# A change to a kernel

A Trainium2 kernel in raw Bass. Each change is traced through the code before it is run; then its result is given, and at the end why.

## The inputs

From the reference program:

~~~python
D_MODEL = 1024
BATCH = 1
SEQ = 256
DEPTH = 2
GRID_W = 64
CTX_LEN = 256
N_MIXERS = 4
N_MOD = 9
BLOCK_Q = 128
ROPE_BASE = 10000.0
EPS = 1e-6
NEG_INF = -1e30
D_FF = 2816
GQA_HEADS = 16
GQA_KV_HEADS = 4
GQA_HEAD_DIM = 64
GQA_WINDOW = 128
DIFF_HEADS = 8
DIFF_HEAD_DIM = 64
HGRN_HEADS = 8
HGRN_KEY_DIM = 128
HGRN_VAL_DIM = D_MODEL // HGRN_HEADS
HGRN_CHUNK = 64
MLA_HEADS = 16
MLA_Q_LORA = 256
MLA_KV_LORA = 256
MLA_NOPE = 64
MLA_ROPE = 32
MLA_V_DIM = 64
RET_HEADS = 4
RET_DK = 128
RET_DV = 128
RET_CHUNK = 128
RET_THETA = 10000.0
DIL_HEADS = 8
DIL_DH = 64
DIL_PATTERNS = ((128, 1), (512, 4), (2048, 16))
DIL_BLOCK = 128
ROPE_THETA = 500000.0
ROT_DIM = DIL_DH // 4
GLA_HEADS = 4
GLA_DK = (D_MODEL // 2) // GLA_HEADS
GLA_DV = D_MODEL // GLA_HEADS
GLA_LOWRANK = 16
GLA_TAU = 16.0
GLA_CHUNK = 64
FFN_HIDDEN = 2816
EVEN_IN = sum(EVEN_SIZES)
EVEN_MIX = RET_HEADS * RET_DV + DIL_HEADS * DIL_DH
GLA_IN = sum(GLA_SIZES)
GLA_MIX = GLA_HEADS * GLA_DV
def setup_inputs(seed=0):
    out = dict(first_inputs(seed))
    for name, value in second_inputs(seed + 1).items():
        if name != "x":
            out[name + "_2"] = value
    return out
def setup_inputs(seed=0):
    import zlib
    import numpy as np
    out = dict(_drawn_inputs(seed))
    spreads = {}
    factors = {'gqa_sinks': 8.0, 'diff_subln_w': 2.794, 'gla_b_a_2': 2.782}
    for name, (base, spread) in spreads.items():
        noise = np.random.default_rng([zlib.crc32(name.encode()), seed]).standard_normal(out[name].shape)
        drawn = base * np.exp(spread * noise) if base else spread * noise
        out[name] = jnp.asarray(drawn.astype(out[name].dtype))
    for name, factor in factors.items():
        out[name] = (out[name] * factor).astype(out[name].dtype)
    return out
~~~

## The kernel

This version passes the check below. Parts that the changes do not touch are left out, as marked.

~~~python
import math
from contextlib import ExitStack
import numpy as np
import concourse.bass as bass
from concourse import mybir
F32 = mybir.dt.float32
F32R = mybir.dt.float32r
U32 = mybir.dt.uint32
ACTF = mybir.ActivationFunctionType
ALU = mybir.AluOpType
AX = mybir.AxisListType
P = 128
S = 256
D = 1024
DT = D // P
FF = 2816
FT = FF // P
KH = FT // 2
NMOD = 9
EPS = 1e-6
NEG = -1e30
H_GQA, KV_GQA, HD = 16, 4, 64
H_DIFF = 8
# ... lines 24 to 31 stand in the diff
    for base in range(0, P, period):
        for block in range(0, dim, 2 * half):
            for j in range(half):
# ... lines 35 to 38 left out
def rope_angles(kind):
    pos = np.arange(S, dtype=np.float32)
    if kind == "axial":
        inv = (10000.0 ** (-np.arange(0, 32, 2, dtype=np.float32) / 32)).astype(np.float32)
        row, col = np.floor(pos / 64), pos % 64
        ang = np.concatenate([row[:, None] * inv, row[:, None] * inv, col[:, None] * inv, col[:, None] * inv], -1)
        return np.tile(ang, (1, 2)).T
    if kind == "ret":
# ... lines 47 to 56 left out
    for kind in ("axial", "ret", "dil"):
# ... lines 58 to 85 left out
    return {k: np.ascontiguousarray(v.astype(v.dtype if v.dtype == np.uint32 else np.float32)) for k, v in c.items()}
COLS = {"norm_w": 48, "final_norm_w": 8, "ada_b": 144, "pre2": 16, "mix2": 16, "post2": 16, "final2": 8,
        "subln": 1, "sinks": 16}
# ... lines 89 to 97 stand in the diff
    with ctx:
        def sem(name):
            return ctx.enter_context(nc.semaphore(name))
        def sb(name, shape, dt=F32, stack=ctx):
            return stack.enter_context(nc.sbuf_tensor(name, shape, dt))
        xT = sb("xT", [P, DT, 2 * S])
        XH = sb("XH", [P, DT, 2 * S], F32R)
        XL = sb("XL", [P, DT, 2 * S], F32R)
        raw = sb("raw", [P, 4, KH, P])
        WH = sb("WH", [P, 4, KH, P], F32R)
        WL = sb("WL", [P, 4, KH, P], F32R)
        mods = sb("mods", [P, 2 * ADA_TILES, 2])
        scaleA = sb("scaleA", [P, 2, 3, DT, 2])
        gates = sb("gates", [P, 2, 3, DT, 2])
        halves = sb("halves", [P, 2, DT])
        cols = sb("cols", [P, N_COLS])
        csil = sb("csil", [P, DT, 2])
        ones_d = sb("ones_d", [P, P])
        ones_e = sb("ones_e", [P, P])
        ones_1 = sb("ones_1", [P, P])
        ident = sb("ident", [P, P])
        sq = sb("sq", [P, 2, 2 * S])
# ... lines 120 to 124 left out
        token = sb("token", [P, 16])
        def arena(*specs):
            stack = ExitStack()
# ... lines 128 to 134 stand in the diff
        rope_t = lambda n: [(f"{n}_cos", [P, S], F32), (f"{n}_sin", [P, S], F32), (f"{n}_rot", [P, P], F32)]
        (g_proj, g_ks, g_vn, g_o, g_mask, g_swap, g_rt, g_nsink, g_cos, g_sin, g_rot, *g_att) = arena(
            ("g_proj", [P, 12, 2 * S], F32), ("g_ks", [P, 2, 2 * S], F32), ("g_vn", [P, 4, 256], F32),
            ("g_o", [P, 4, 1024], F32), ("g_mask", [P, 2, 512], F32), ("g_swap", [P, P], F32), ("g_rt", [P, 2, S], F32),
            ("g_nsink", [P, 16], F32), *rope_t("g"), *att_tiles("g"))
        (d_q, d_kv, d_vn, d_o, d_ss, d_rt, d_lam, d_lw, d_zero, d_cos, d_sin, d_rot, *d_att) = arena(
# ... lines 141 to 143 left out
        (r_proj, r_vn, r_o, l_o, r_rt, r_mask, r_dmask, r_sm, r_cos, r_sin, r_rot, l_cos, l_sin, l_rot, *l_att) = arena(
# ... lines 145 to 147 left out
        (a_proj, a_vn, a_kn, a_o, a_la, a_zm, a_b, a_el, a_st, a_sm, a_sum, a_mask, a_low, a_w2, a_ba,
         a_wr, a_wh, a_wl) = arena(
# ... lines 150 to 154 left out
            ("a_wr", [P, DT, P], F32), ("a_wh", [P, DT, P], F32R), ("a_wl", [P, DT, P], F32R))
        a_eb = a_zm[:, :, :].rearrange("p a (h n) -> p (a h) n", h=2)
        a_en = a_b
# ... lines 158 to 168 stand in the diff
        piece_done = sem("piece_done")
        act_bank = sem("act_bank")
        dve_bank = sem("dve_bank")
# ... lines 172 to 174 left out
        sq_ready = sem("sq_ready")
        sq_sum = sem("sq_sum")
# ... lines 177 to 179 left out
        n_low = sem("n_low")
# ... lines 181 to 185 left out
        def rows(w):
            return w.rearrange("(k p) n -> p k n", p=P)
        gemms = []
        state = {"p0": 0, "e0": 0, "r0": 0, "norms": 0, "hid": 0, "split": 0}
        steps = []
        def add(g):
# ... lines 192 to 195 left out
            else:
                state["e0"] += g.iters
            gemms.append(g)
            steps.append(("gemm", g))
            return g
        def x_in(k, t):
# ... lines 202 to 204 left out
        def norm(t, weight, shift=None, mode="split"):
            n = dict(i=state["norms"], t=t, weight=weight, shift=shift, mode=mode, h0=state["split"],
                     last=gemms[-1] if gemms and steps[-1][0] != "norm" else None)
            state["norms"] += 1
            state["split"] += DT if mode == "split" else 0
            steps.append(("norm", n))
            return n
        def ada_norm(l, n, t):
            return norm(t, lambda k, half: scaleA[:, l, n, k, half:half + 1],
                        lambda k, half: mods[:, l * ADA_TILES + 3 * n * DT + k, half:half + 1])
# ... lines 215 to 224 stand in the diff
            steps.append(("ffn_end", None))
        def proj(n, w, iters, t, dst, col0=0):
            w = rows(w)
            return add(Gemm("proj", iters, DT, t, lambda i, b: w[:, :, bass.ds(i * 512 + (col0 + P * b), P)],
                            x_in, lambda k: (n_low, n["h0"] + k + 1), dst=dst))
        def out_proj(w, t, ready, gate):
            w = rows(w)
            return add(Gemm("res", 2, DT, t, lambda i, b: w[:, :, bass.ds(i * 512 + P * b, P)],
                            x_in, ready, gate=gate))
        gate1 = lambda l, n: (lambda d, half: gates[:, l, n, bass.ds(d, 1), half:half + 1].rearrange("p o h -> p (o h)"))
        gate2 = lambda n: (lambda d, half: halves[:, n, bass.ds(d, 1)])
        mix_out = [sem(f"mix_out{m}") for m in range(4)]
        dil_out = sem("dil_out")
# ... lines 238 to 256 stand in the diff
            ffn(n, S, gate2(0), A["ffn_pre_w_gate_2"][l], A["ffn_pre_w_up_2"][l], A["ffn_pre_w_down_2"][l])
            n = plain_norm("mix2", l)
            if l == 0:
                mixer(2, n, [(A["ab_w_in_2"][0], 7, S, r_proj, 0)], A["ab_w_out_2"][0], S, gate2(1))
            else:
                mixer(3, n, [(A["gla_w_in_2"][0], 6, S, a_proj, 0)], A["gla_w_out_2"][0], S, gate2(1))
            n = plain_norm("post2", l)
            ffn(n, S, gate2(0), A["ffn_post_w_gate_2"][l], A["ffn_post_w_up_2"][l], A["ffn_post_w_down_2"][l])
        plain_norm("final2", 0, "out")
        following = {id(g): nxt for g, nxt in zip(gemms, gemms[1:] + [None])}
        def res_tile(g, i, b):
            return i * 2 + b // 2 if g.k == KH else i * 4 + b
# ... lines 269 to 304 left out
        class Att:
            def __init__(self, name, jobs, tiles, cols_o, onat, sink=False, x0=0, out=None, squares=None):
                self.jobs, (self.s, self.p, self.pt, self.small) = jobs, tiles
                self.cols, self.sink, self.onat, self.x0, self.squares = cols_o, sink, onat, x0, squares
                self.scores = sem(f"{name}_scores")
                self.max = sem(f"{name}_max")
                self.exp = sem(f"{name}_exp")
                self.norm = sem(f"{name}_norm")
                self.turned = sem(f"{name}_turned")
                self.pt_ready = sem(f"{name}_pt_ready")
                self.o_done = sem(f"{name}_o_done")
                self.o_read = sem(f"{name}_o_read")
                self.o_turned = sem(f"{name}_o_turned")
                self.o_high = sem(f"{name}_o_high")
                self.o_free = out
                self.squared = sem(f"{name}_squared")
# ... lines 321 to 363 left out
        class HeadNorm:
            def __init__(self, name, data, chunks, joined, centre, gate, x0, out, scale=None):
                self.data, self.chunks, self.joined, self.centre = data, chunks, joined, centre
                self.gate, self.x0, self.out, self.scale = gate, x0, out, scale
                self.mean = sem(f"{name}_mean")
                self.centred = sem(f"{name}_centred")
                self.squared = sem(f"{name}_squared")
                self.var = sem(f"{name}_var")
                self.root = sem(f"{name}_root")
                self.gated = sem(f"{name}_gated")
                self.high = sem(f"{name}_high")
                self.sig = sem(f"{name}_sig")
# ... lines 376 to 384 left out
        for kind, what in steps:
            if kind == "gemm":
                seen = what
            if kind == "mix":
                last_proj[what] = seen
# ... lines 390 to 397 left out
            total += 16 * len(consts[m])
            tables_at[m] = total
        turn_before_mix = {0: 2, 1: 5, 2: 8, 3: 11}
# ... lines 401 to 416 stand in the diff
                    for b in range(4):
                        if g.p0 > 0 or not isinstance(i, int):
                            sp.wait_ge(split_done, 4 * it + (b - 3))
                        sp.dma_start(raw[:, b, 0:g.k, :], g.src(i, b)).then_inc(raw_ready[b], 16)
                load(0)
                with sp.Fori(1, g.iters) as i:
                    load(i)
        @block.gpsimd
        def _(pool):
            pool.dma_start(cols[:, :], A["cols"]).then_inc(in_loaded, 16)
# ... lines 427 to 433 stand in the diff
                        pool.wait_ge(gs["zero"], 1)
                        pool.dma_start(a_wr[:, :, 0:GLA_R], rows(A["gla_w_in_2"][0])[:, :, 3072:3072 + GLA_R]).then_inc(tables, 16)
                    else:
# ... lines 437 to 461 stand in the diff
                down = g.k == KH
                if g.kind == "res":
                    out = bank[4 + (b // 2 if down else b % 2)]
                    if not down or a == 0:
                        r = g.r0 + (2 * i + b // 2 if down else 4 * i + b)
                        pe.wait_ge(res_done, r + 1)
                else:
                    out = bank[b]
                    pe.wait_ge(dve_bank if a else act_bank, 2 * (g.e0 + i) + (1 + b // 2))
                for k in range(g.k):
                    kk = k + (KH * a if down else 0)
                    if first and (b < 2 if down else b == 0):
                        pe.wait_ge(*g.ready(kk))
                    high, low = g.rhs(kk, g.t)
                    start = k == 0 and (a == 0 or not down)
                    stop = k == g.k - 1 and (a == 1 or not down)
                    o = out[:, 0:g.t]
                    nc.tensor.matmul(o, WH[:, b, k, :], high, start=start, stop=False)
                    nc.tensor.matmul(o, WH[:, b, k, :], low, start=False, stop=False)
                    last = nc.tensor.matmul(o, WL[:, b, k, :], high, start=False, stop=stop)
                last.then_inc(piece_done, 1)
# ... lines 483 to 489 stand in the diff
                for k in range(DT):
                    pe.wait_ge(sq_ready, DT * n["i"] + k + 1)
                    nc.tensor.matmul(bank[6][:, 0:n["t"]], ones_d[:, :], sq[:, k % 2, 0:n["t"]], start=(k == 0),
                                     stop=(k == DT - 1)).then_inc(sq_sum, 1)
            def banks_free(g):
                pe.wait_ge(act_bank, 2 * (g.e0 + g.iters) + 2)
                pe.wait_ge(dve_bank, 2 * (g.e0 + g.iters) + 2)
                pe.wait_ge(res_done, g.r0 + 2)
            def rotate(m):
                for n, (src, tile, rot, _, _) in enumerate(ropes[m]):
                    if n >= 4:
                        pe.wait_ge(rot_read[m], n - 3)
                    nc.tensor.matmul(bank[n % 4][:, 0:S], rot[:, :], src[:, tile, 0:S], start=True,
# ... lines 503 to 582 left out
            def mix1():
# ... lines 584 to 593 left out
                for h in range(H_DIFF):
                    pe.wait_ge(dif_scaled, 1 + h // 4)
                    for t in range(2):
                        c0 = (h % 2) * S + t * P
# ... lines 598 to 624 left out
            def mix3():
# ... lines 626 to 639 left out
                for h in range(H_GLA):
                    for t in range(2):
                        c0 = (h % 2) * S + t * P
# ... lines 643 to 652 left out
                for h in range(H_GLA):
# ... lines 654 to 673 left out
                    for e in range(2):
# ... lines 675 to 678 left out
                        for n in range(1, 4):
                            c0 = e * 256 + n * 64
                            last = nc.tensor.matmul(o[:, c0:c0 + 64], a_st[:, h % 2, n - 1, e * P:(e + 1) * P],
# ... lines 682 to 686 left out
            for kind, what in steps:
                if kind == "gemm":
                    gemm(what)
                elif kind == "norm":
                    norm_sums(what)
                elif kind == "mix":
                    mixes[what]()
        @block.scalar
        def _(act):
            count = [0]
            def link(ins):
                count[0] += 1
                ins.then_inc(act_self, 1)
                act.wait_ge(act_self, count[0])
            act.wait_ge(in_loaded, 64)
            nc.scalar.activation(csil[:, :, :], csil[:, :, :], ACTF.Silu).then_inc(csil_ready, 1)
            def high(g, i, b):
                q = g.p0 + 4 * i + b
                act.wait_ge(raw_ready[b], (g.p0 // 4 + i) * 16 + 16)
                if g.p0 > 0 or not isinstance(i, int):
                    act.wait_ge(piece_done, q - 3)
# ... lines 708 to 710 left out
            def body(g, i, ahead):
                q = g.p0 + 4 * i
                t = g.t
                for b in range(4):
                    if g.kind == "up" and b % 2 == 0:
                        act.wait_ge(piece_done, q + (b + 1))
                        nc.scalar.activation(sg[:, b // 2, 0:t], bank[b][:, 0:t], ACTF.Silu).then_inc(act_bank, 1)
                    if g.kind == "proj" and b % 2 == 0:
                        act.wait_ge(piece_done, q + (b + 1))
                        nc.scalar.activation(g.dst[:, bass.ds(i * 4 + b, 1), 0:t], bank[b][:, 0:t].rearrange("p (o n) -> p o n", o=1),
                                             ACTF.Copy).then_inc(act_bank, 1)
                    if g.kind == "up" and b == 2:
                        hidden(g, i, 0)
                    if ahead:
                        high(*ahead, b)
                    if g.kind == "up" and b == 3:
                        hidden(g, i, 1)
            def hidden(g, i, half):
                f = 2 * i + half
                act.wait_ge(dve_bank, 2 * (g.e0 + i) + (3 + half))
                nc.scalar.activation(HH[:, bass.ds(f, 1), 0:g.t], hf[:, half:half + 1, 0:g.t], ACTF.Copy).then_inc(hid_high, 1)
            def gemm(g):
# ... lines 733 to 738 left out
                nxt = following[id(g)]
                body(g, g.iters - 1, (nxt, 0) if nxt else None)
            def norm_act(n):
                t = n["t"]
                for k in range(DT):
                    if n["last"]:
                        act.wait_ge(res_done, x_ready(n, k))
                    if k == 0 and not n["last"] and n["i"] > 0:
                        act.wait_ge(n_mul, DT * n["i"])
                    if k >= 2 or n["i"] > 0:
                        act.wait_ge(sq_sum, DT * n["i"] + k - 1)
                    nc.scalar.activation(sq[:, k % 2, 0:t], xT[:, k, 0:t], ACTF.Square).then_inc(sq_ready, 1)
                act.wait_ge(sq_sum, DT * n["i"] + DT)
                nc.scalar.activation(rstd[:, 0:t], bank[6][:, 0:t], ACTF.Sqrt, bias=eps[:, 0:1]).then_inc(n_root, 1)
                if n["mode"] != "split":
                    return
                for k in range(DT):
                    act.wait_ge(n_mul, DT * n["i"] + k + 1)
# ... lines 757 to 763 left out
            def store_v(m):
                for n, (_, dst) in enumerate(v_groups(m)):
                    act.wait_ge(v_turned[m], n + 1)
                    nc.scalar.activation(dst, bank[6 + n % 2][:, :].rearrange("p (g n) -> p g n", g=4), ACTF.Copy).then_inc(v_stored[m], 1)
            def attention(a):
                jobs, n = a.jobs, len(a.jobs)
                for s in range(n + 6):
# ... lines 771 to 792 left out
                    if a.squares is None and s >= 6 and jobs[s - 6]["last"]:
                        o = jobs[s - 6]["o"]
                        act.wait_ge(a.o_turned, o + 1)
                        nc.scalar.activation(XH[:, a.x0 + o, 0:a.cols], bank[1 + 2 * (o % 2)][:, 0:a.cols], ACTF.Copy).then_inc(a.o_high, 1)
            def head_norm(h):
                for c in range(h.chunks):
                    d = h.data[:, 2 * c:2 * c + 2, :]
                    dst = sq[:, c % 2, :].rearrange("p (e n) -> p e n", e=2)
# ... lines 801 to 804 left out
                    nc.scalar.activation(dst, d, ACTF.Square).then_inc(h.squared, 1)
                    if h.gate:
                        src, t0 = h.gate
                        if c >= 2:
                            act.wait_ge(h.gated, c - 1)
                        nc.scalar.activation(sg[:, c % 2, :].rearrange("p (e n) -> p e n", e=2),
                                             src[:, t0 + 2 * c:t0 + 2 * c + 2, :], ACTF.Silu).then_inc(h.sig, 1)
                    act.wait_ge(h.var, c + 1)
                    nc.scalar.activation(tn[:, c % 2, :].rearrange("p (e n) -> p e n", e=2), stat_of(h, 2 + c % 2), ACTF.Sqrt,
                                         bias=eps[:, 0:1]).then_inc(h.root, 1)
# ... lines 815 to 817 left out
            def mix0():
                act.wait_ge(act_bank, 2 * (last_proj[0].e0 + last_proj[0].iters) + 2)
# ... lines 820 to 824 left out
            def mix1():
# ... lines 826 to 830 left out
                nc.scalar.activation(d_ss[:, :], d_ss[:, :], ACTF.Sqrt, scale=1.0 / P, bias=eps[:, 0:1]).then_inc(dif_root, 1)
# ... lines 832 to 842 left out
            def mix3():
# ... lines 844 to 848 left out
                nc.scalar.activation(a_la[:, :, :], a_la[:, :, :], ACTF.Ln, bias=ones_1[:, 0:1]).then_inc(gs["ln"], 1)
# ... lines 850 to 865 left out
            for kind, what in steps:
                if kind == "gemm":
                    gemm(what)
                elif kind == "norm":
                    norm_act(what)
# ... lines 871 to 877 stand in the diff
            act.wait_ge(out_done, 16)
        @block.vector
        def _(dve):
            count = [0]
            def link(ins):
                count[0] += 1
                ins.then_inc(dve_self, 1)
                dve.wait_ge(dve_self, count[0])
            turns = [0]
            def release():
                turns[0] += 1
                nc.vector.memset(token[:, turns[0]:turns[0] + 1], 0.0).then_inc(arena_free, 1)
            nc.vector.memset(ones_d[:, :], 1.0 / D)
            nc.vector.memset(ones_1[:, :], 1.0)
            nc.vector.memset(eps[:, :], EPS).then_inc(hid_low, 2)
            nc.vector.memset(ones_e[:, :], 1.0 / P)
            nc.vector.memset(halves[:, 0, :], 0.5).then_inc(dve_bank, 2)
            nc.vector.memset(halves[:, 1, :], 1.0).then_inc(res_done, 2)
            nc.vector.memset(token[:, 0:1], 0.0).then_inc(act_bank, 2)
            def low(g, i, b):
# ... lines 898 to 923 stand in the diff
            def body(g, i, ahead):
                q, t = g.p0 + 4 * i, g.t
                down = g.k == KH
                for b in range(4):
                    if g.kind == "up":
                        half = b // 2
                        if b % 2:
                            dve.wait_ge(piece_done, q + (b + 1))
                            dve.wait_ge(act_bank, 2 * (g.e0 + i) + (3 + half))
                            dve.wait_ge(hid_low, 2 * i + (g.hid0 + half + 1))
                            nc.vector.tensor_tensor(hf[:, half, 0:t], sg[:, half, 0:t], bank[b][:, 0:t], ALU.mult).then_inc(dve_bank, 1)
                    if g.kind == "proj" and b % 2:
                        dve.wait_ge(piece_done, q + (b + 1))
                        nc.vector.tensor_copy(g.dst[:, bass.ds(i * 4 + b, 1), 0:t],
                                              bank[b][:, 0:t].rearrange("p (o n) -> p o n", o=1)).then_inc(dve_bank, 1)
                    if g.kind == "res" and (b % 2 or not down):
                        dve.wait_ge(piece_done, q + (b + 1))
                        d = res_tile(g, i, b)
                        src = bank[4 + (b // 2 if down else b % 2)]
                        for half in range(t // S):
                            cs = slice(half * S, half * S + S)
                            x = xT[:, bass.ds(d, 1), cs]
                            last = nc.vector.scalar_tensor_tensor(
                                out=x, in0=src[:, cs].rearrange("p (o n) -> p o n", o=1), scalar=g.gate(d, half), in1=x,
                                op0=ALU.mult, op1=ALU.add)
                        last.then_inc(res_done, 1)
                    if g.kind == "up" and b == 2:
                        hidden_low(g, i, 0)
                    if ahead:
                        low(*ahead, b)
                    if g.kind == "up" and b == 3:
                        hidden_low(g, i, 1)
            def hidden_low(g, i, half):
                f = 2 * i + half
                dve.wait_ge(hid_high, g.hid0 + f + 1)
# ... lines 959 to 968 stand in the diff
                link(nc.vector.reciprocal(rstd[:, 0:t], rstd[:, 0:t]))
                def scaled(k):
                    if n["mode"] == "split" and k >= 2:
                        dve.wait_ge(n_low, n["h0"] + k - 1)
                    for half in range(t // S):
                        cs = slice(half * S, half * S + S)
                        dst = tn[:, k % 2, cs] if n["mode"] == "split" else xT[:, k, cs]
                        last = nc.vector.scalar_tensor_tensor(out=dst, in0=xT[:, k, cs], scalar=n["weight"](k, half),
                                                              in1=rstd[:, cs], op0=ALU.mult, op1=ALU.mult)
                    last.then_inc(n_mul, 1)
                def rest(k):
                    dve.wait_ge(n_high, n["h0"] + k + 1)
                    if n["shift"]:
                        for half in range(t // S):
                            cs = slice(half * S, half * S + S)
                            last = nc.vector.scalar_tensor_tensor(
                                out=XL[:, k, cs], in0=tn[:, k % 2, cs], scalar=n["shift"](k, half),
                                in1=XH[:, k, cs].bitcast(F32), op0=ALU.add, op1=ALU.subtract)
                    else:
                        last = nc.vector.tensor_tensor(XL[:, k, 0:t], tn[:, k % 2, 0:t], XH[:, k, 0:t].bitcast(F32), ALU.subtract)
                    last.then_inc(n_low, 1)
# ... lines 990 to 998 left out
            def rotate(m):
                tmp = rope_tmp[m]
                dve.wait_ge(tables, tables_at[m])
                for n, (src, tile, _, cos, sin) in enumerate(ropes[m]):
# ... lines 1003 to 1006 left out
                    nc.vector.tensor_tensor(tmp[:, n % 2, :], bank[n % 4][:, 0:S], sin[:, :], ALU.mult).then_inc(rot_read[m], 1)
                    link(nc.vector.tensor_tensor(x, x, cos[:, :], ALU.mult))
                    nc.vector.tensor_tensor(x, x, tmp[:, n % 2, :], ALU.add).then_inc(roped[m], 1)
            def attention(a):
                jobs, n = a.jobs, len(a.jobs)
                for s in range(n + 7):
                    if 1 <= s <= n:
# ... lines 1014 to 1019 left out
                        else:
# ... lines 1021 to 1024 left out
                            nc.vector.scalar_tensor_tensor(out=a.p[:, (s - 1) % 2, 0:nk], in0=a.logits(s - 1, 1), scalar=sm[:, 5:6],
                                                           in1=a.logits(s - 1, 0), op0=ALU.mult, op1=ALU.add).then_inc(a.norm, 1)
                    if 4 <= s < n + 4:
# ... lines 1028 to 1030 left out
                        nc.vector.tensor_scalar(a.onat[:, j["t"], j["c0"]:j["c0"] + j["width"]], bank[6 + (s - 4) % 2][:, 0:j["width"]],
                                                sm[:, 6:7], None, ALU.mult).then_inc(a.o_read, 1)
                    if s < n:
# ... lines 1034 to 1039 left out
                        for m in range(nm):
# ... lines 1041 to 1044 left out
                            if a.sink:
                                nc.vector.tensor_scalar(sm[:, 0:1], sm[:, 6:7], -HD ** -0.5, g_nsink[:, j["head"]:j["head"] + 1],
                                                        ALU.mult, ALU.min).then_inc(a.max, 1)
                            else:
                                nc.vector.tensor_scalar(sm[:, m:m + 1], sm[:, 6 + m:7 + m], -HD ** -0.5, None, ALU.mult).then_inc(a.max, 1)
                    if a.squares is None and s >= 7 and jobs[s - 7]["last"]:
                        o = jobs[s - 7]["o"]
                        dve.wait_ge(a.o_high, o + 1)
                        nc.vector.tensor_tensor(XL[:, a.x0 + o, 0:a.cols], bank[1 + 2 * (o % 2)][:, 0:a.cols],
                                                XH[:, a.x0 + o, 0:a.cols].bitcast(F32), ALU.subtract).then_inc(a.o_free, 1)
            def head_norm(h):
                for c in range(h.chunks):
# ... lines 1057 to 1063 left out
                    if h.gate:
                        link(nc.vector.tensor_tensor(d, d, r, ALU.mult))
                        dve.wait_ge(h.sig, c + 1)
                        nc.vector.tensor_tensor(d, d, sg[:, c % 2, :].rearrange("p (e n) -> p e n", e=2), ALU.mult).then_inc(h.gated, 1)
                    else:
                        nc.vector.scalar_tensor_tensor(out=d, in0=d, scalar=h.scale[:, 0:1], in1=r, op0=ALU.mult,
                                                       op1=ALU.mult).then_inc(h.gated, 1)
# ... lines 1071 to 1078 left out
            def mix1():
                dve.wait_ge(tables, tables_at[1])
                lp = d_lam[:, :].rearrange("p (a b) -> p a b", b=2)
                nc.vector.tensor_tensor(d_lw[0:64, 8:10], lp[:, :, 0], lp[:, :, 1], ALU.mult).then_inc(lam_prod, 1)
# ... lines 1083 to 1092 left out
                for half in range(2):
                    o = d_o[:, :, half * 512:half * 512 + 512].rearrange("p t (h n) -> p t h n", h=4)
                    inv = d_ss[:, :].rearrange("p (t h o) -> p t h o", t=2, o=1)[:, :, 4 * half:4 * half + 4, :]
                    nc.vector.tensor_tensor(o, o, inv.to_broadcast([P, 2, 4, P]), ALU.mult).then_inc(dif_scaled, 1)
                for i in range(4):
                    dve.wait_ge(dif_high, i + 1)
                    nc.vector.scalar_tensor_tensor(
                        out=XL[:, 2 * i:2 * i + 2, 0:S], in0=bank[i][:, :].rearrange("p (e n) -> p e n", e=2), scalar=d_lw[:, 0:1],
                        in1=XH[:, 2 * i:2 * i + 2, 0:S].bitcast(F32), op0=ALU.mult, op1=ALU.subtract).then_inc(mix_out[1], 2)
            def mix2():
                rotate(2)
                for h in range(H_RET):
# ... lines 1105 to 1107 left out
                    nc.vector.tensor_tensor(r_sm[:, h % 2, :], bank[h % 2][:, 0:384], r_mask[:, h, :], ALU.mult).then_inc(ret_masked, 1)
                head_norm(hn[2])
                attention(dil)
            def mix3():
# ... lines 1112 to 1130 left out
                nc.vector.tensor_tensor(e3, b3[:, :, GLA_C - 1:GLA_C].to_broadcast([P, 16, GLA_C]), b3, ALU.subtract).then_inc(gs["bd"], 1)
                q, k = a_proj[:, 0:4, :], a_proj[:, 4:8, :]
                dve.wait_ge(gs["eb"], 1)
                nc.vector.scalar_tensor_tensor(out=q, in0=q, scalar=P ** -0.5, in1=a_eb[:, :, :], op0=ALU.mult, op1=ALU.mult).then_inc(gs["qt"], 1)
                dve.wait_ge(gs["el"], 1)
                nc.vector.tensor_tensor(a_el[:, :, :], k, a_el[:, :, :], ALU.mult).then_inc(gs["ko"], 1)
                dve.wait_ge(gs["eb"], 2)
                dve.wait_ge(gs["ko"], 1)
                nc.vector.tensor_tensor(k, k, a_en[:, :, :], ALU.mult).then_inc(gs["kt"], 1)
                for h in range(H_GLA):
# ... lines 1141 to 1144 left out
                    for n in range(3):
# ... lines 1146 to 1148 left out
                        else:
                            dve.wait_ge(gs["st"], 3 * h + n)
                            c0 = n * GLA_C + GLA_C - 1
                            nc.vector.scalar_tensor_tensor(out=a_st[:, h % 2, n, :], in0=a_st[:, h % 2, n - 1, :],
                                                           scalar=a_eb[:, h, c0:c0 + 1], in1=bank[2 + n][:, 0:256],
                                                           op0=ALU.mult, op1=ALU.add).then_inc(gs["st"], 1)
                head_norm(hn[3])
            mixes = [mix0, mix1, mix2, mix3]
            for kind, what in steps:
                if kind == "gemm":
                    if what.kind == "proj" and what is last_proj[3]:
                        nc.vector.memset(a_wr[:, :, :], 0.0).then_inc(gs["zero"], 1)
                    gemm(what)
                elif kind == "norm":
                    norm_dve(what)
# ... lines 1164 to 1170 stand in the diff
          "ffn_post_w_gate_2", "ffn_post_w_up_2", "ffn_post_w_down_2"]
def kernel(**inputs):
    import concourse.bacc as bacc
    from concourse.bass_utils import run_bass_kernel_spmd as run
    def col(a):
# ... lines 1176 to 1178 left out
    packed = {"norm_w": col(inputs["norm_w"]), "final_norm_w": col(inputs["final_norm_w"]), "ada_b": col(inputs["ada_b"]),
              "pre2": col(inputs["ffn_pre_norm_2"]), "mix2": col(inputs["mix_norm_2"]), "post2": col(inputs["ffn_post_norm_2"]),
              "final2": col(inputs["final_norm_2"]), "subln": col(inputs["diff_subln_w"]),
              "sinks": np.broadcast_to(np.asarray(inputs["gqa_sinks"]).reshape(1, -1), (P, H_GQA))}
    arrays["cols"] = np.ascontiguousarray(np.concatenate([packed[n] for n in COLS], 1))
    arrays["c_cols"] = np.ascontiguousarray(np.stack([col(inputs["c"]), col(inputs["c_ctx"])], 2))
# ... lines 1185 to 1189 left out
    A = {n: nc.dram_tensor(f"in_{n}", a.shape, mybir.dt.from_np(a.dtype), kind="ExternalInput").ap() for n, a in arrays.items()}
    A["out"] = nc.dram_tensor("out_T", (D, S), F32, kind="ExternalOutput").ap()
# ... lines 1192 to 1194 left out
~~~

## The check

Each version is built for the chip and then run in the instruction-level simulator with its race detector on. The run must end, and the outputs must be finite and agree with the reference within bounds. A version can fail by a data race, a semaphore race, a deadlock, NaN or inf, wrong values, a read of memory that it has not written, or a refusal by the build. The simulator fills memory that was never written with NaN and refuses most reads of bytes that still belong to an earlier tile. The race detector takes semaphore waits and drains, with what follows from them, as order. Queue order serves between TensorE's matmuls and transposes, except in the row-tile case below; on another engine it does not order a compute instruction's write after an earlier compute instruction's read, whatever the distance. It also counts as data races, when nothing orders them, two engines on one PSUM bank and 32-partition quadrant, reads included; two matmuls from different row tiles of one tiling mode into one bank and quadrant; and two Pool instructions in which different Q7 cores both read or both write the same 16 partitions, the cores being counted from each operand's start partition. A wait on an engine's compute instruction covers its earlier compute instructions. Most reads of SBUF or PSUM bytes last written under another tensor's name are refused, padding included.

## Change 1, to the kernel above

~~~diff
--- before.py
+++ after.py
@@ -24,8 +24,7 @@
 LAMBDA_INIT = 0.8 - 0.6 * math.exp(-0.3 * 1)
 H_RET, H_DIL = 4, 8
 H_GLA, GLA_DV, GLA_C, GLA_R = 4, 256, 64, 16
-ADA_SLOTS = 6
-ADA_UNITS = 2 * NMOD * D // 256
+ADA_FIRST = 16
 ADA_TILES = NMOD * DT
 def rope_rotation(dim, half, period):
     r = np.zeros((P, P), np.float32)
@@ -89,9 +88,11 @@
 COL_AT = dict(zip(COLS, np.cumsum([0] + list(COLS.values()))[:-1].tolist()))
 N_COLS = sum(COLS.values())
 class Gemm:
-    def __init__(self, kind, iters, k, t, src, rhs, ready, dst=None, gate=None, hid0=0):
+    def __init__(self, kind, iters, k, t, src, rhs, ready, dst=None, gate=None, hid0=0, ada=None):
         self.kind, self.iters, self.k, self.t, self.src, self.rhs, self.ready = kind, iters, k, t, src, rhs, ready
         self.dst, self.gate, self.hid0 = dst, gate, hid0
+        self.norm_sums = 0
+        self.ada = ada
         self.p0 = self.e0 = self.r0 = 0
 def build(nc, A):
     ctx = ExitStack()
@@ -128,7 +129,8 @@
             got = [sb(n, s, d, stack) for n, s, d in specs]
             stack.close()
             return got
-        (ada_ring,) = arena(("ada_ring", [P, ADA_SLOTS, DT, 256], F32))
+        (ada_first,) = arena(("ada_first", [P, ADA_FIRST // 2, DT, 256], F32))
+        ada_slot = sq[:, :, :].rearrange("p a (k n) -> p (a k) n", n=P)
         HH, HL = arena(("HH", [P, FT, 2 * S], F32R), ("HL", [P, FT, 2 * S], F32R))
         att_tiles = lambda n: [(f"{n}_s", [P, 4, 512], F32), (f"{n}_p", [P, 2, 512], F32),
                                (f"{n}_pt", [P, 2, 512], F32), (f"{n}_small", [P, 64, 8], F32)]
@@ -158,11 +160,11 @@
         bank = [ctx.enter_context(nc.psum_tensor(f"bank{i}", [P, 512], F32)) for i in range(8)]
         in_loaded = sem("in_loaded")
         raw_ready = [sem(f"raw_ready{b}") for b in range(4)]
-        ada_ready = [sem(f"ada_ready{n}") for n in range(ADA_SLOTS)]
+        ada_first_ready = [sem(f"ada_first{n}") for n in range(ADA_FIRST // 2)]
+        ada_ready = sem("ada_ready")
         ada_used = sem("ada_used")
         ada_out = sem("ada_out")
         csil_ready = sem("csil_ready")
-        mods_ready = sem("mods_ready")
         setup_done = sem("setup_done")
         h_done = sem("h_done")
         split_done = sem("split_done")
@@ -215,10 +217,12 @@
         def plain_norm(name, l, mode="split"):
             at = COL_AT[name] + DT * l
             return norm(S, lambda k, half: cols[:, at + k:at + k + 1], None, mode)
-        def ffn(n, t, gate, wg, wu, wd):
+        def ffn(n, t, gate, wg, wu, wd, ada=None):
             wg, wu, wd = rows(wg), rows(wu), rows(wd)
+            first_sums = DT * (n["i"] + 1)
             up = add(Gemm("up", KH, DT, t, lambda i, b: (wg, wu)[b % 2][:, :, bass.ds(i * 256 + b // 2 * P, P)],
-                          x_in, lambda k: (n_low, n["h0"] + k + 1), hid0=state["hid"]))
+                          x_in, lambda k: (n_low, n["h0"] + k + 1), hid0=state["hid"], ada=ada))
+            up.norm_sums = first_sums
             add(Gemm("res", 4, KH, t, lambda i, b: wd[:, KH * (b % 2):KH * (b % 2) + KH, bass.ds(i * 256 + b // 2 * P, P)],
                      hid_in, lambda k: (hid_low, up.hid0 + k + 3), gate=gate))
             state["hid"] += FT
@@ -238,19 +242,20 @@
         mix_ready = [lambda k: (mix_out[0], k + 1), lambda k: (mix_out[1], k + 1),
                      lambda k: (mix_out[2], k + 1) if k < 4 else (dil_out, k - 3), lambda k: (mix_out[3], k + 1)]
         def mixer(m, n, projs, w_out, t, gate):
+            steps.append(("mix_start", m))
             for w, iters, tt, dst, col0 in projs:
                 proj(n, w, iters, tt, dst, col0)
             steps.append(("mix", m))
             out_proj(w_out, t, mix_ready[m], gate)
         for l in range(2):
-            ffn(ada_norm(l, 0, 2 * S), 2 * S, gate1(l, 0), A["ffn_w_gate"][l, 0], A["ffn_w_up"][l, 0], A["ffn_w_down"][l, 0])
+            ffn(ada_norm(l, 0, 2 * S), 2 * S, gate1(l, 0), A["ffn_w_gate"][l, 0], A["ffn_w_up"][l, 0], A["ffn_w_down"][l, 0], ada=(ADA_FIRST, ADA_FIRST + 8 * KH)[l])
             if l == 0:
                 mixer(0, ada_norm(0, 1, 2 * S), [(A["gqa_w_in"][0], 3, 2 * S, g_proj, 0)], A["gqa_w_out"][0], 2 * S, gate1(0, 1))
             else:
                 mixer(1, ada_norm(1, 1, 2 * S), [(A["diff_w_in"][0], 2, S, d_q, 0), (A["diff_w_in"][0], 4, 2 * S, d_kv, 1024)],
                       A["diff_w_out"][0], S, gate1(1, 1))
             t = 2 * S if l == 0 else S
-            ffn(ada_norm(l, 2, t), t, gate1(l, 2), A["ffn_w_gate"][l, 1], A["ffn_w_up"][l, 1], A["ffn_w_down"][l, 1])
+            ffn(ada_norm(l, 2, t), t, gate1(l, 2), A["ffn_w_gate"][l, 1], A["ffn_w_up"][l, 1], A["ffn_w_down"][l, 1], ada=(ADA_FIRST + 4 * KH, None)[l])
         plain_norm("final_norm_w", 0, "replace")
         for l in range(2):
             n = plain_norm("pre2", l)
@@ -401,16 +406,9 @@
         block = ctx.enter_context(nc.Block())
         @block.sync
         def _(sp):
-            ada = A["ada_w"].rearrange("l (k p) n -> p l k n", p=P)
-            for l in range(2):
-                def load_ada(i, first):
-                    for s in range(ADA_SLOTS):
-                        if not first:
-                            sp.wait_ge(ada_used, i * ADA_SLOTS + (l * ADA_UNITS // 2 - ADA_SLOTS + s + 1))
-                        sp.dma_start(ada_ring[:, s], ada[:, l, :, bass.ds(i * (256 * ADA_SLOTS) + 256 * s, 256)]).then_inc(ada_ready[s], 16)
-                load_ada(0, l == 0)
-                with sp.Fori(1, ADA_UNITS // 2 // ADA_SLOTS) as i:
-                    load_ada(i, False)
+            ada = rows(A["ada_w"][0])
+            for u in range(ADA_FIRST // 2):
+                sp.dma_start(ada_first[:, u], ada[:, :, u * 256:(u + 1) * 256]).then_inc(ada_first_ready[u], 16)
             for g in gemms:
                 def load(i):
                     it = g.p0 // 4 + i
@@ -427,7 +425,22 @@
             pool.dma_start(csil[:, :, :], A["c_cols"]).then_inc(in_loaded, 16)
             pool.dma_start(ident[:, :], A["ident"]).then_inc(in_loaded, 16)
             pool.dma_start(xT[:, :, :], A["xT"].rearrange("(k p) n -> p k n", p=P)).then_inc(in_loaded, 16)
-            for m in range(4):
+            def stream_ada(g):
+                pool.wait_ge(sq_sum, g.norm_sums)
+                def load(tile, layer, col):
+                    pool.wait_ge(ada_used, tile)
+                    pool.dma_start(ada_slot[:, :, :], rows(A["ada_w"][layer])[:, :, bass.ds(col, P)]).then_inc(ada_ready, 16)
+                tiles = min(4 * g.iters, 2 * ADA_TILES - g.ada)
+                if g.ada < ADA_TILES < g.ada + tiles:
+                    with pool.Fori(g.ada, ADA_TILES) as n:
+                        load(n, 0, n * P)
+                    with pool.Fori(ADA_TILES, g.ada + tiles) as n:
+                        load(n, 1, n * P - ADA_TILES * P)
+                else:
+                    layer = g.ada // ADA_TILES
+                    with pool.Fori(g.ada, g.ada + tiles) as n:
+                        load(n, layer, n * P - layer * ADA_TILES * P)
+            def load_tables(m):
                 pool.wait_ge(arena_free, turn_before_mix[m])
                 for dst, name in consts[m]:
                     if name is None:
@@ -437,25 +450,32 @@
                         src = A[name]
                         d = dst[tuple([slice(None)] * len(dst.shape))]
                         pool.dma_start(d, src).then_inc(tables, 16)
+            for kind, what in steps:
+                if kind == "gemm" and what.ada is not None:
+                    stream_ada(what)
+                if kind == "mix_start":
+                    load_tables(what)
             pool.wait_ge(tables, tables_at[3])
         @block.tensor
         def _(pe):
             pe.wait_ge(csil_ready, 1)
-            def ada_turn(i, first):
-                for u in range(ADA_SLOTS):
-                    pe.wait_ge(ada_ready[u], 16 * i + 16)
-                    if u % 3 == 0 and not first:
-                        pe.wait_ge(ada_out, 2 * i + (u // 3 - 1))
-                    for half in range(2):
-                        c0 = 2 * (2 * (u % 3) + half)
-                        for k in range(DT):
-                            last = nc.tensor.matmul(bank[6 + u // 3][:, c0:c0 + 2], ada_ring[:, u, k, half * P:(half + 1) * P],
-                                                    csil[:, k, :], start=(k == 0), stop=(k == DT - 1))
-                    last.then_inc(ada_used, 1)
-            ada_turn(0, True)
-            with pe.Fori(1, ADA_UNITS // ADA_SLOTS) as i:
-                ada_turn(i, False)
-            pe.wait_ge(ada_out, ADA_UNITS // 3)
+            for u in range(ADA_FIRST // 2):
+                pe.wait_ge(ada_first_ready[u], 16)
+                for half in range(2):
+                    c0 = 2 * (2 * u + half)
+                    for k in range(DT):
+                        last = nc.tensor.matmul(bank[7][:, c0:c0 + 2], ada_first[:, u, k, half * P:(half + 1) * P],
+                                                csil[:, k, :], start=(k == 0), stop=(k == DT - 1))
+            last.then_inc(ada_used, ADA_FIRST)
+            def ada_piece(g, i, b):
+                n = 4 * i + (g.ada + b)
+                pe.wait_ge(ada_ready, n * 16 - 16 * (ADA_FIRST - 1))
+                if b == 0:
+                    pe.wait_ge(ada_out, i + g.ada // 4)
+                for k in range(DT):
+                    last = nc.tensor.matmul(bank[7][:, 2 * b:2 * b + 2], ada_slot[:, k, :], csil[:, k, :],
+                                            start=(k == 0), stop=(k == DT - 1))
+                last.then_inc(ada_used, 1)
             def piece(g, i, b, first):
                 a = b % 2
                 pe.wait_ge(split_done, g.p0 + 4 * i + (b + 1))
@@ -483,7 +503,15 @@
             def gemm(g):
                 for b in range(4):
                     piece(g, 0, b, True)
-                with pe.Fori(1, g.iters) as i:
+                    if g.ada is not None:
+                        ada_piece(g, 0, b)
+                whole = g.iters if g.ada is None else min(g.iters, (2 * ADA_TILES - g.ada) // 4)
+                with pe.Fori(1, whole) as i:
+                    for b in range(4):
+                        piece(g, i, b, False)
+                        if g.ada is not None:
+                            ada_piece(g, i, b)
+                for i in range(whole, g.iters):
                     for b in range(4):
                         piece(g, i, b, False)
             def norm_sums(n):
@@ -871,7 +899,7 @@
                 elif kind == "mix":
                     mixes[what]()
                     turn[0] += 1
-                else:
+                elif kind == "ffn_end":
                     turn[0] += 1
             act.wait_ge(n_mul, DT * state["norms"])
             act.dma_start(A["out"].rearrange("(k p) n -> p k n", p=P), xT[:, :, 0:S]).then_inc(out_done, 16)
@@ -898,26 +926,28 @@
                 dve.wait_ge(h_done, g.p0 + 4 * i + (b + 1))
                 nc.vector.tensor_tensor(WL[:, b, 0:g.k, :], raw[:, b, 0:g.k, :], WH[:, b, 0:g.k, :].bitcast(F32),
                                         ALU.subtract).then_inc(split_done, 1)
+            ab = COL_AT["ada_b"]
+            def ada_store(tile0, tiles):
+                bias = cols[:, bass.ds(tile0 + ab, tiles)].rearrange("p (n o) -> p n o", o=1).to_broadcast([P, tiles, 2])
+                nc.vector.tensor_tensor(mods[:, bass.ds(tile0, tiles), :], bank[7][:, 0:2 * tiles].rearrange("p (n o) -> p n o", o=2),
+                                        bias, ALU.add).then_inc(ada_out, tiles // 4)
+            def derive(t0, t1):
+                dve.wait_ge(ada_out, t1 // 4)
+                for l in range(2):
+                    for n in range(3):
+                        m0 = l * ADA_TILES + 3 * n * DT
+                        if t0 < m0 + 2 * DT <= t1:
+                            w0 = COL_AT["norm_w"] + (3 * l + n) * DT
+                            w = cols[:, w0:w0 + DT].rearrange("p (n o) -> p n o", o=1).to_broadcast([P, DT, 2])
+                            link(nc.vector.scalar_tensor_tensor(out=scaleA[:, l, n], in0=mods[:, m0 + DT:m0 + 2 * DT, :], scalar=1.0,
+                                                                in1=w, op0=ALU.add, op1=ALU.mult))
+                        if t0 < m0 + 3 * DT <= t1:
+                            link(nc.vector.tensor_scalar(gates[:, l, n], mods[:, m0 + 2 * DT:m0 + 3 * DT, :],
+                                                         1.0 if n == 1 else 0.5, None, ALU.mult))
             dve.wait_ge(in_loaded, 64)
-            ab = COL_AT["ada_b"]
-            with dve.Fori(0, ADA_UNITS // ADA_SLOTS) as i:
-                for half in range(2):
-                    dve.wait_ge(ada_used, i * ADA_SLOTS + 3 * half + 3)
-                    bias = cols[:, bass.ds(i * 12 + (ab + 6 * half), 6)].rearrange("p (n o) -> p n o", o=1).to_broadcast([P, 6, 2])
-                    nc.vector.tensor_tensor(mods[:, bass.ds(i * 12 + 6 * half, 6), :],
-                                            bank[6 + half][:, 0:12].rearrange("p (n o) -> p n o", o=2), bias, ALU.add).then_inc(ada_out, 1)
-            dve.wait_ge(ada_out, ADA_UNITS // 3)
-            for l in range(2):
-                for n in range(3):
-                    m0 = l * ADA_TILES + 3 * n * DT
-                    w0 = COL_AT["norm_w"] + (3 * l + n) * DT
-                    w = cols[:, w0:w0 + DT].rearrange("p (n o) -> p n o", o=1).to_broadcast([P, DT, 2])
-                    nc.vector.scalar_tensor_tensor(out=scaleA[:, l, n], in0=mods[:, m0 + DT:m0 + 2 * DT, :], scalar=1.0, in1=w,
-                                                   op0=ALU.add, op1=ALU.mult)
-                    last = nc.vector.tensor_scalar(gates[:, l, n], mods[:, m0 + 2 * DT:m0 + 3 * DT, :], 1.0 if n == 1 else 0.5,
-                                                   None, ALU.mult)
-            last.then_inc(mods_ready, 1)
-            dve.wait_ge(mods_ready, 1)
+            dve.wait_ge(ada_used, ADA_FIRST)
+            ada_store(0, ADA_FIRST)
+            derive(0, ADA_FIRST)
             release()
             for b in range(4):
                 low(gemms[0], 0, b)
@@ -959,10 +989,23 @@
                 nc.vector.tensor_tensor(HL[:, bass.ds(f, 1), 0:g.t], hf[:, half:half + 1, 0:g.t],
                                         HH[:, bass.ds(f, 1), 0:g.t].bitcast(F32), ALU.subtract).then_inc(hid_low, 1)
             def gemm(g):
-                with dve.Fori(0, g.iters - 1) as i:
+                nxt = following[id(g)]
+                if g.ada is None:
+                    with dve.Fori(0, g.iters - 1) as i:
+                        body(g, i, (g, i + 1))
+                    body(g, g.iters - 1, (nxt, 0) if nxt else None)
+                    return
+                def store(i):
+                    dve.wait_ge(ada_used, 4 * i + (g.ada + 4))
+                    ada_store(i * 4 + g.ada, 4)
+                whole = min(g.iters, (2 * ADA_TILES - g.ada) // 4)
+                with dve.Fori(0, min(whole, g.iters - 1)) as i:
                     body(g, i, (g, i + 1))
-                nxt = following[id(g)]
-                body(g, g.iters - 1, (nxt, 0) if nxt else None)
+                    store(i)
+                body(g, g.iters - 1, (nxt, 0))
+                if whole == g.iters:
+                    store(g.iters - 1)
+                derive(g.ada, g.ada + 4 * whole)
             def norm_dve(n):
                 t, i0 = n["t"], DT * n["i"]
                 dve.wait_ge(n_root, n["i"] + 1)
@@ -1164,7 +1207,7 @@
                 elif kind == "mix":
                     mixes[what]()
                     release()
-                else:
+                elif kind == "ffn_end":
                     release()
 _FIXED = ["ffn_w_gate", "ffn_w_up", "ffn_w_down", "gqa_w_in", "gqa_w_out", "diff_w_in", "diff_w_out", "ada_w",
           "ffn_pre_w_gate_2", "ffn_pre_w_up_2", "ffn_pre_w_down_2", "ab_w_in_2", "ab_w_out_2", "gla_w_in_2", "gla_w_out_2",
~~~

### Trace

1. The diff by hunk:
 - Constants: `ADA_FIRST = 16` replaces the ring constants.
 - `Gemm` gains `ada` and `norm_sums`.
 - Arena: `ada_first` [P, 8, 8, 256] replaces `ada_ring`. `ada_slot` is a view of `sq`.
 - Semaphores: eight `ada_first_ready`, one `ada_ready`. `mods_ready` goes.
 - `ffn` passes `ada` to its up gemm and records `norm_sums`.
 - `mixer` adds a `mix_start` step. Three ffns get ada starts.
 - SP: eight loads only.
 - Pool: `stream_ada` and `load_tables`, driven by `steps`.
 - PE: 16 tiles at first into bank 7, then `ada_piece` after each up piece.
 - ACT and DVE: `elif kind == "ffn_end"`.
 - DVE: `ada_store` into `mods`, `derive` into `scaleA` and `gates`, a `store` per up iteration.

2. Constants by hand. `FT = 2816 // 128` = 22, `KH` = 11, `DT` = 8, `ADA_TILES` = 72, total 144 tiles. The up gemm has 11 iterations of 4 pieces, so it can carry 44 tiles. In step order:
 - ffn (0,0): `ada=16`, tiles 16 to 59.
 - ffn (0,2): `ADA_FIRST + 4 * KH` = 60, tiles 60 to 103.
 - ffn (1,0): `ADA_FIRST + 8 * KH` = 104, `min(44, 40)` = 40, tiles 104 to 143; `whole` = 10.
 All 144 tiles are covered once.

3. Do the semaphores agree with those counts? The initial PE loop ends `last.then_inc(ada_used, ADA_FIRST)`, giving 16. Pool's first streamed tile waits `ada_used` >= 16, then loads. PE waits `n * 16 - 16 * 15`: n=16 gives 16, n=37 gives 352 = 22 loads, n=143 gives 2048 = 128 loads. Exact. Each DMA waits for the previous tile's consumption, so only one increments `ada_ready` at a time and the partial-count hazard of overlapping DMAs does not arise.
 `ada_out` gets 16//4 = 4 from the first store, then 1 per store: 15 after ffn (0,0), 26 after (0,2), 36 after (1,0). PE's `i + g.ada // 4` asks 4 at ada=16, i=0; 9 at i=5; 14 at i=10. `derive` asks 15, 26 and 36. All are met.

4. Is there a cycle between PE, DVE and Pool? DVE's `body(g, i, (g, i + 1))` issues the next low splits before `store(i)`. PE runs piece(i,3), ada_piece(i,3), piece(i+1,0), then waits `ada_out` for store(i). Body(i) needs PE only through piece(i,3), and store(i) needs ada_piece(i,3), which precedes the wait. On the last trip with `whole` = 10, DVE skips the store and PE runs iteration 10 without ada pieces. No cycle appears in the printed lines.

5. Is bank 7 shared unsafely? PE writes columns 0 to 7 while no store is reading: at b=0 it waits for the previous `ada_out`, and DVE reads only after all four tiles. The norm sums use bank 6. Each tile's K chain finishes before the next `start`, so the whole-bank bit clear of `first_mm` (the Trainium skill's PSUM page) destroys no open sum. Data of finished columns stays. The initial 16 tiles use 32 columns of bank 7, likewise read after `ada_used` 16.

6. Is `sq` safe as a slot? Norm matmuls read it; the last increments `sq_sum` to `DT * (n["i"] + 1)`, and Pool waits for that before its first DMA, which also follows ACT's squares through `sq_ready`. The DMA writes through a view of the tensor `sq`, so the name agrees. The next norm's Square waits `res_done` from the down gemm, which DVE increments after later PE pieces; those follow all ada matmuls. Closed by `act.wait_ge(res_done, x_ready(n, k))`.

7. Space: `ada_first` takes 8 × 8 × 256 × 4 = 65,536 bytes, below the existing `HH` plus `HL` at 2 × 22 × 512 × 4 = 90,112 bytes in the same arena scheme. No growth. The new matmuls are fp32 with two columns, as before; bank 7 is read by VectorE with only one PSUM input. Pool touches SBUF and DRAM only, through DMA.

8. Pool order: `stream_ada` of (0,0), `load_tables(0)`, `stream_ada` of (0,2), then of (1,0), then `load_tables(1)` and on. Table waits use `arena_free` counts 2, 5, 8, 11, and `mix_start` no longer counts as a release because of the `ffn_end` tests. The order matches the consumers' order.

9. Who writes `scaleA` and `gates` before each read? `derive(t0, t1)` writes scale (l, n) when `t0 < m0 + 2 * DT <= t1`, with `m0 = l * 72 + 24 * n`. Scale ends:
 - (0,0): 16, in derive(0,16). Read by the first norm afterwards. Fine.
 - (0,1): 40, in derive(16,60). Read by the mixer 0 norm afterwards. Fine.
 - (0,2): 48 + 16 = 64. Condition `16 < 64 <= 60` is false, so derive(16,60) skips it. `60 < 64 <= 104` is true, so derive(60,104) writes it.
 - (1,0): 88, in derive(60,104). (1,1): 112 and (1,2): 136, in derive(104,144).

10. When is scale (0,2) read? `ffn(ada_norm(l, 2, t), ...)` evaluates `ada_norm` first, which appends the norm step; `ffn` then appends the up gemm. On DVE the step order is therefore norm_dve for (0,2), then `gemm` of its up with the 11 stores, then `derive(60, 104)`. `scaled(k)` reads `scalar=n["weight"](k, half)`, which is `scaleA[:, 0, 2, k, half:half + 1]`, before any instruction has written it. The removed block wrote all six before any norm. Could another printed line fill it? `scaleA` is allocated on `ctx`, not in an arena, and the only writer in the diff is `derive`.

11. The root cause is a count: the scale tiles of (0,2) are 56 to 63, and only tiles through 59 exist when that norm runs; 60 to 63 are multiplied during the up gemm that consumes this norm's output. The skip covers all eight k, since the scale is derived in one instruction.

12. Does the same gap hit others? Shifts (0,2) are tiles 48 to 55, present. Gates: (0,0) ends at 24, read by the down gemm after derive(16,60). (0,1) ends at 48, in time. (0,2) ends at 72 and is derived at the end of its up gemm, before its down gemm. (1,0) at 96, (1,1) at 120 and (1,2) at 144 are in time. Only scale (0,2) is late.

13. Effect: the simulator fills never-written memory with NaN. The `scalar_tensor_tensor` reads those bytes as its scalar in all eight tiles. The read is on the same engine as the later write and precedes it with linked semaphore steps and gemm waits between, so it would not show as a race.

14. Weighing: steps 3 to 8 show no deadlock, bank conflict or space fault. The read in step 10 is certain on every schedule. Since `scaleA` never held another tensor, no stale-name refusal applies; the form is NaN or a report of an unwritten read. Forecast: failure with NaN starting in the norm of ffn (0,2).

Verdict before the run: it produces NaN or inf (chance of passing: 3 in 100).

### Result

The version failed with a data race.

~~~text
RaceCondition: Single-core race (core 0)
READ(ones_d) without proper synchronization with prior op WRITE(ones_d) which is DVE instruction #1, but this READ is only synchronized with DVE instructions through #0.
Prior Instruction I-13025 : DVE Memset out=[dt.float32@ones_d_set:[[128, 128], [1, 128]]] mode=Const constant=981467136 
Current Instruction I-1340 :  PE Matmult wait:S[sq_ready]>=1 out=[dt.float32@bank6_set:[[512, 128], [1, 512]]] in=[dt.float32@sq_set:[[1024, 128], [1, 512]], dt.float32@ones_d_set:[[128, 128], [1, 128]]] start_tensor_calc=True stop_tensor_calc=False tile_size=(128, 128) tile_position=(0, 0)  update:S[sq_sum]++1
~~~

## Trying a fix

PE's first norm matmul reads `ones_d` knowing DVE only through #0; the memset is DVE #1. Its `sq_ready` wait reaches ACT, whose first Square waits on nothing from DVE. The deleted `pe.wait_ge(ada_out, ADA_UNITS // 3)` had ordered PE after the memsets, and through `sq_sum` had ordered ACT's `eps` read too. Waiting for the first `ada_store`, right after the initial tiles, restores both.

Step 10's fault stands behind it: scale (0,2) ends at 64, but 16 + 44 = 60. `ADA_FIRST` must be 20, giving starts 20, 64 and 108. The last stream then has 36 tiles, so `whole` = 9 and DVE's loop covers iterations 0 to 8 before `body` 10. Iteration 9 needs its own `body`, without a store.

~~~diff
--- before.py
+++ after.py
@@ -25,5 +25,5 @@
 H_RET, H_DIL = 4, 8
 H_GLA, GLA_DV, GLA_C, GLA_R = 4, 256, 64, 16
-ADA_FIRST = 16
+ADA_FIRST = 20
 ADA_TILES = NMOD * DT
 def rope_rotation(dim, half, period):
@@ -468,4 +468,5 @@
                                                 csil[:, k, :], start=(k == 0), stop=(k == DT - 1))
             last.then_inc(ada_used, ADA_FIRST)
+            pe.wait_ge(ada_out, ADA_FIRST // 4)
             def ada_piece(g, i, b):
                 n = 4 * i + (g.ada + b)
@@ -1003,4 +1004,6 @@
                     body(g, i, (g, i + 1))
                     store(i)
+                for i in range(whole, g.iters - 1):
+                    body(g, i, (g, i + 1))
                 body(g, g.iters - 1, (nxt, 0))
                 if whole == g.iters:
~~~

The first store follows every memset and needs only the initial tiles, so PE's wait for 5 adds no cycle. `derive(20, 64)` now writes scale (0,2) before its norm. `ada_out` totals 5 + 11 + 11 + 9 = 36, as the last `derive` asks. `ada_first` grows to 81,920 bytes, below 90,112 for `HH` and `HL`, and uses two more semaphores. The semaphore total and ordering in left-out lines are the remaining risks; a pass is likely. Chance of passing: 80 in 100.

The patched version passed the check.

The pass confirms the patch as a whole; it was not run on a chip. It cures the race, and gives up the overlap of the first norm sums with the first `ada_store`. `dve.wait_ge(in_loaded, 64)` also stands before that store, but the initial tiles already follow it: ACT waits for the same count before `csil_ready`, and PE waits for `csil_ready` before those tiles. The forecast's "must be 20" is too strict: the count asks for at least 20, so that `ADA_FIRST` + 44 reaches 64. No run tested `ADA_FIRST = 20` or the added loop alone.

## Why change 1 failed

The check takes semaphore waits, with what follows from them, as order, and a wait on an engine's compute instruction covers that engine's earlier compute instructions. Before the change, PE's wait for all `ada_out` counts (72 // 3 = 24) thus covered the memsets as well as the `mods` stores that it counted. The wait on `ada_out` that the change adds on PE, in `ada_piece`, comes only after the first norm.

On a chip the order is truly missing, and the Trainium skill's overview calls unsynchronized access a real hazard. The memsets start at once while PE waits for loads, so harm there is unclear; not run.

The trace in hindsight. No step visited the lost order. Step 1 notes that `mods_ready` goes but does not list the removed `pe.wait_ge(ada_out, ADA_UNITS // 3)` or what it protected. Step 4 sought cycles only, and step 6 followed `sq` but not the other matmul operand, `ones_d[:, :]`. A walk of PE from its first instruction to the first `norm_sums` would have met it.

Step 14's "Steps 3 to 8 show no deadlock, bank conflict or space fault" left races out. Its forecast of NaN, like the verdict, was wrong for this run, because PE meets the race in the first norm, before the norm of ffn (0,2). Step 11's "root cause" fits only that later fault.

The second fault, of steps 9 to 11, holds in the printed code. It was not run.

To carry over. When a change removes a wait, list what that wait ordered besides its own data, and trace each access that relied on it, such as PE's first read of `ones_d`, to an order that remains.
